# A change to a kernel

A Trainium2 kernel in raw Bass. Each change is traced through the code before it is run; then its result is given, and at the end why.

## The inputs

From the reference program:

~~~python
D_MODEL = 1024
BATCH = 1
SEQ = 128
DEPTH = 1
DEC_BATCH = 1
DEC_SEQ = 512
PAST_LEN = 128
GRID_W = 64
EPS = 1e-6
FOURIER_GROUPS = 8
FOURIER_GROUP_DIM = 128
FOURIER_DIM = FOURIER_GROUPS * FOURIER_GROUP_DIM
D_INNER = 2 * D_MODEL
HEAD_DIM = 64
N_HEADS = D_INNER // HEAD_DIM
N_GROUPS = 4
HEADS_PER_GROUP = N_HEADS // N_GROUPS
D_STATE = 128
GN = N_GROUPS * D_STATE
CONV_DIM = D_INNER + 2 * GN
CONV_W = 5
CHUNK = 128
COL_Z = FOURIER_DIM
COL_XBC = COL_Z + D_INNER
COL_DT = COL_XBC + CONV_DIM
COL_GATE = COL_DT + 2 * N_HEADS
D_IN_PROJ = COL_GATE + 2 * D_MODEL
PEER_HEADS = 8
N_KEYS = 128
N_EXPERTS = N_KEYS * N_KEYS
D_KEY = 256
HALF_KEY = D_KEY // 2
TOPK = 16
TOKEN_BLOCK = 128
kernel_name = 'hybrid_fnet_ssd_peer_diffusion_step'
_drawn_inputs = setup_inputs
def setup_inputs(seed: int = 0) -> dict:
    key = jax.random.key(seed)
    ks = jax.random.split(key, 32)
    f32 = jnp.float32
    nrm = lambda k, shape, s: jax.random.normal(k, shape, f32) * s
    dt0 = jnp.exp(jax.random.uniform(ks[14], (DEPTH, 2, N_HEADS), f32, np.log(1e-3), np.log(1e-1)))
    return {
        'x_prompt': nrm(ks[0], (BATCH, SEQ, D_MODEL), 1.0),
        'x_sample': nrm(ks[1], (DEC_BATCH, DEC_SEQ, D_MODEL), 1.0),
        'state_ssd': nrm(ks[2], (DEC_BATCH, DEPTH, 2, N_HEADS, HEAD_DIM, D_STATE), 0.1),
        'c': nrm(ks[3], (DEC_BATCH, D_MODEL), 1.0),
        'c_ctx': nrm(ks[4], (D_MODEL,), 1.0),
        'w_ada': nrm(ks[5], (DEPTH, D_MODEL, 6 * D_MODEL), 0.3 * D_MODEL ** -0.5),
        'b_ada': nrm(ks[6], (DEPTH, 6 * D_MODEL), 0.02),
        'norm_mix_pre': 1.0 + nrm(ks[7], (DEPTH, D_MODEL), 0.02),
        'norm_mix_post': 1.0 + nrm(ks[8], (DEPTH, D_MODEL), 0.02),
        'norm_ffn_pre': 1.0 + nrm(ks[9], (DEPTH, D_MODEL), 0.02),
        'norm_ffn_post': 1.0 + nrm(ks[10], (DEPTH, D_MODEL), 0.02),
        'w_in': nrm(ks[11], (DEPTH, D_MODEL, D_IN_PROJ), D_MODEL ** -0.5),
        'w_conv': nrm(ks[12], (DEPTH, CONV_W, CONV_DIM), CONV_W ** -0.5),
        'b_conv': nrm(ks[13], (DEPTH, CONV_DIM), 0.02),
        'a_log': jnp.log(jax.random.uniform(ks[15], (DEPTH, 2, N_HEADS), f32, 1.0, 16.0)),
        'dt_bias': dt0 + jnp.log(-jnp.expm1(-dt0)),
        'd_skip': 1.0 + nrm(ks[16], (DEPTH, 2, N_HEADS), 0.1),
        'ssd_norm': 1.0 + nrm(ks[17], (DEPTH, D_INNER), 0.02),
        'w_fourier': nrm(ks[18], (DEPTH, FOURIER_DIM, D_MODEL), FOURIER_DIM ** -0.5),
        'w_ssd_out': nrm(ks[19], (DEPTH, D_INNER, D_MODEL), D_INNER ** -0.5),
        'w_out': nrm(ks[20], (DEPTH, D_MODEL, D_MODEL), D_MODEL ** -0.5),
        'peer_query': nrm(ks[21], (DEPTH, D_MODEL, PEER_HEADS * D_KEY), D_MODEL ** -0.5),
        'peer_sub_keys': nrm(ks[22], (DEPTH, PEER_HEADS, 2, N_KEYS, HALF_KEY), HALF_KEY ** -0.5),
        'peer_u': nrm(ks[23], (DEPTH, N_EXPERTS, D_MODEL), D_MODEL ** -0.5),
        'peer_v': nrm(ks[24], (DEPTH, N_EXPERTS, D_MODEL), D_MODEL ** -0.5),
    }
def setup_inputs(seed=0):
    import zlib
    import numpy as np
    out = dict(_drawn_inputs(seed))
    spreads = {}
    factors = {'state_ssd': 3.555,
     'norm_mix_post': 4.766,
     'norm_ffn_post': 8.0,
     'd_skip': 2.868,
     'ssd_norm': 4.597}
    for name, (base, spread) in spreads.items():
        noise = np.random.default_rng([zlib.crc32(name.encode()), seed]).standard_normal(out[name].shape)
        drawn = base * np.exp(spread * noise) if base else spread * noise
        out[name] = __import__('jax').numpy.asarray(drawn.astype(out[name].dtype))
    for name, factor in factors.items():
        out[name] = (out[name] * factor).astype(out[name].dtype)
    return out
~~~

## The kernel

This version passes the check below. Parts that the changes do not touch are left out, as marked.

~~~python
from contextlib import ExitStack, contextmanager
import numpy as np
import concourse.bass as bass
from concourse import mybir
from concourse.bass import ds
F32 = mybir.dt.float32
BF16 = mybir.dt.bfloat16
U32 = mybir.dt.uint32
I32 = mybir.dt.int32
ACT = mybir.ActivationFunctionType
ALU = mybir.AluOpType
AX = mybir.AxisListType
P = 128
D = 1024
# ... lines 15 to 21 left out
DI = HEADS * HD
# ... lines 23 to 28 left out
PH, TOPK, NKEY = 8, 16, 128
# ... lines 30 to 69 left out
for n_, t_ in enumerate(WO_ORDER):
# ... lines 71 to 73 left out
for n_, t_ in enumerate(WO_ORDER):
# ... lines 75 to 79 left out
def unit_user(n):
    half, pair = (n % 4, n // 4) if n < 8 else divmod(n, 2)
# ... lines 82 to 86 left out
CSTEPS = PH * TOPK + LEAD
# ... lines 88 to 92 left out
    at, done, s = {}, 0, 0
    places = [(name, i) for name in WITH if name[:2] != "WO" for i in range(4)]
    for name, i in places + [(name, i) for i in range(4) for name in ("WO0", "WO1")]:
        at[name, i] = []
# ... lines 97 to 102 left out
PICKS = PH * TOPK
APART, WHOLE = (1, 2), (3, 4)
GATHERED = 3 * PICKS
APART_LEAD = 40
V_ROWS, U_ROWS, LATE_ROWS = (0, 1, 2, 3), (4, 5, 6, 7), (6, 7, 8, 9)
def row_slot(kind, k):
    j = k - PICKS
# ... lines 110 to 115 left out
ROW_ORDER = ([row for j in range(PICKS + LEAD) for row in [("u", j)] * (j < PICKS) + [("v", j - LEAD)] * (j >= LEAD)]
             + [row for j in range(2 * PICKS + APART_LEAD)
                for row in [("u", PICKS + j)] * (j < 2 * PICKS) + [("v", PICKS + j - APART_LEAD)] * (j >= APART_LEAD)])
def turns(slots):
    seen, number, before = {}, [], []
    for k, slot in enumerate(slots):
# ... lines 122 to 124 left out
    return number, before
ROW_TURN, ROW_BEFORE = turns([row_slot(kind, k) for kind, k in ROW_ORDER])
ROW_NUMBER = {row: n for n, row in enumerate(ROW_ORDER)}
ASTEPS = 2 * PICKS + APART_LEAD
# ... lines 129 to 141 stand in the diff
SECOND_ORDER = list(range(HALF))
NSLOT = 6
BLOCKS = ([("u", i) for i in FIRST_ORDER]
          + [blk for i in SECOND_ORDER for blk in (("v", i), ("u", HALF + i))]
          + [("v", HALF + i) for i in SECOND_ORDER])
B_SLOT = ([n % NSLOT for n in range(HALF)] + [n % NSLOT for n in range(2 * HALF)] + [n % NSLOT for n in range(HALF)])
B_TURN, B_BEFORE = turns(B_SLOT)
B_NUMBER = {blk: n for n, blk in enumerate(BLOCKS)}
U_ORDER = FIRST_ORDER + [HALF + i for i in SECOND_ORDER]
S_NUMBER = {i: n for n, i in enumerate(U_ORDER)}
def after_step(n):
    return 16 * n + 24
# ... lines 154 to 159 stand in the diff
    for n in range(2 * PH):
        step = after_step(n)
        if step + 8 < START_1:
            where = ("first", GATES_FIRST[n])
        elif step < START_BETWEEN:
            where = ("build", max(0, step - START_1) * UNITS // sum(APART_BUILD))
        elif step < START_LAST:
            where = ("between", (step - START_BETWEEN) * HALF // APART_BETWEEN)
        else:
            where = ("last",)
        at.setdefault(where, []).append(PH + n)
    return at
APART_GATES = gates_of_apart()
GROUPS, IN_GROUP = 8, 2 * P // 8
CHUNK = 4
MULT_LAG = 20
def mults_at():
    at = {}
    for n in range(HALF):
# ... lines 179 to 185 stand in the diff
BESIDE = {2: 3, 5: 4, 8: 5}
THIRDS = (0, 3, 6, KT)
COPY_AT = {u + 1: i for u, i in BESIDE.items()}
# ... lines 189 to 211 left out
    def __call__(self, ins, wait=None):
# ... lines 213 to 220 left out
        start, before = self.n, self.marks
# ... lines 222 to 226 left out
def layer_kernel(nc, a, outs):
    y_out, st_out = outs
    with ExitStack() as ctx:
# ... lines 230 to 233 left out
        bank = [ctx.enter_context(nc.psum_tensor(f"bank{i}", [P, 512], F32)) for i in range(8)]
        shp = sb("shape_consts", [P, 7, P])
        sel = sb("sel_sb", [P, HEADS])
        ident, tri, ones = shp[:, 0, :], [shp[:, 1, :], shp[:, 2, :]], shp[:, 3, :]
# ... lines 238 to 257 left out
        def at(kb, n):
            o = int(kb * KB)
            assert o + n <= 200 * KB, (kb, n)
            return arena[:, o:o + n]
# ... lines 262 to 295 left out
        Us = [at(kb, NT * 512).rearrange("p (t c) -> p t c", t=NT) for kb in (92, 119.5)]
# ... lines 297 to 304 left out
        yTl = [at(kb, 4 * LAT).rearrange("p (k t) -> p k t", k=4) for kb in (158, 54, 64, 74)]
# ... lines 306 to 315 left out
        rows = [[at(kb, D) for kb in two] for two in ((92, 84), (96, 88), (106, 158), (131.25, 162))]
        h2Tc = at(102, KT * P).rearrange("p (k t) -> p k t", k=KT)
        h2a = at(178, 2 * D).rearrange("p (t c) -> p t c", t=2)
        h2Tp = [at(kb, KT * 2 * P).rearrange("p (k t) -> p k t", k=KT) for kb in (52, 150)]
# ... lines 320 to 340 left out
        def row(kind, t):
            return rows[kind][1 if t else 0]
        score_w = at(76, 2 * 16 * P).rearrange("p (t n) -> p t n", t=2)
        score_a = [at(kb, 2 * P) for kb in (*range(142, 150), *range(158, 162), 127.25, 128.25, 129.25, 130.25)]
        rowbuf = [at(kb, D) for kb in (166, 170, 174, 186, 92, 96, 190, 194, 110, 114)]
        pv_c, pv_a = at(135.25, D), [at(16, D), at(178, D)]
        tables_c = [at(125.75 + 0.5 * i, PICKS) for i in range(3)]
        tables_a = [at(kb, 2 * PICKS) for kb in (198, 199, 108)]
# ... lines 349 to 360 stand in the diff
        blocks = [at(20 + 4 * i, D) for i in range(NSLOT)]
        Aw = at(44, HALF * 2 * P).rearrange("p (i t) -> p i t", i=HALF)
        def entries(which, n, count=1):
            first = PICKS
# ... lines 365 to 381 left out
        iota = shp[:, 6, :]
        S = {}
        def s(name):
            if name not in S:
                S[name] = sem(name)
            return S[name]
        NAMES = ("consts_in cond_in cond_rows_in cond_rows_ready x_in pos_in w_free ada_free ada_dots ada_dots_2 cond_rows_2_in cond_rows_2_ready dtT_full dtT_out tr_act tm_full tm_free tr_full tr_free cond_ready ada_rows ada_done coef_ready "
                 "identb_ready x_ready ssq1 var1 std1 xn_ready wdt_in dt_full nega v_ready softp dA_ready cs_full "
                 "tmc_ready exps_ready tabs_ready ch_full ch_free conv_done silu_done cb_full cb_done h0_in "
                 "xd_ready st_full st_free cst_out eb_ready dAg_ready e_full e_done m_done yo_full y_full csb_ready csT_full csT_ready "
# ... lines 392 to 398 stand in the diff
        w_in = [sem("w_slot0_in"), sem("w_slot1_in")]
        ada_in = [sem(f"ada_slot{i}_in") for i in range(4)]
        dot_in = [sem(f"dot_slot{i}_in") for i in range(DOT_SLOTS)]
        dot_2_in = [sem(f"late_dot_slot{i}_in") for i in range(DOT_SLOTS)]
        row_in = [sem(f"row_slot{i}_in") for i in range(10)]
# ... lines 404 to 409 stand in the diff
        CONSTS = ["shp", "sel", "ada_b", "norms", "ssd_norm", "conv_w", "conv_b", "a_log", "dt_bias", "d_skip"]
        def wait_alone(eng, semaphore, value):
            eng.wait_ge(semaphore, value)
# ... lines 413 to 415 left out
        def _(sp):
# ... lines 417 to 428 left out
            for i, name in enumerate(("a_log", "dt_bias", "d_skip")):
# ... lines 430 to 526 left out
            def block_free(n):
# ... lines 528 to 533 left out
                if kind == "u":
                    sp.wait_ge(s("s_full"), S_NUMBER[i] + 1)
                else:
                    sp.wait_ge(s("av_done"), i + 1)
            def load_block(n):
                kind, i = BLOCKS[n]
                block_free(n)
                if HALF <= n < HALF + NSLOT and B_SLOT[n] >= 4:
                    sp.wait_ge(s("g_full"), UNITS)
                src = a["peer_ut"][i] if kind == "u" else a["peer_v"][NKEY * i:NKEY * i + NKEY, :]
# ... lines 544 to 549 stand in the diff
                    load_block(HALF)
                    load_block(HALF + 1)
                sp.wait_ge(s("gs_staged"), (IN_GROUP // UNIT) * (q + 1))
                sp.dma_start(gates_far[q], staged[q % 2].rearrange("p i t -> p (i t)")).then_inc(staged_out[q % 2], 16)
            sp.wait_ge(staged_out[1], 8 * GROUPS)
            for n in range(HALF + 2, len(BLOCKS)):
                load_block(n)
            sp.wait_ge(s("out_done"), 16 * NT)
            sp.wait_ge(s("cst_out"), NG * 32 + 16)
        @block.tensor
        def _(pe):
            for nm in ("y_full",):
                pe.nop().then_inc(s(nm), 1)
            mm = nc.tensor.matmul
# ... lines 564 to 566 left out
            def ada_rows(n):
# ... lines 568 to 571 left out
                for k in range(KT):
                    last = mm(bank[n % 2][0:2, :], cond[:, k, :], w[:, k, :], start=(k == 0), stop=(k == KT - 1))
                last.then_inc(s("ada_free"), 1)
            def turn_ada(b, first, end):
                pe.wait_ge(s("ada_rows"), end // 4)
                for m in range(first, end):
                    last = nc.tensor.transpose(bank[b][:, 2 * (m - first):2 * (m - first) + 2], adar[0:2, m * P:(m + 1) * P],
                                               ident[0:2, 0:2])
# ... lines 580 to 584 left out
            def transpose_unit(u, blocks, bk=None):
# ... lines 586 to 591 left out
                for i, blk in enumerate(blocks):
                    last = nc.tensor.transpose(b[:, i * P:(i + 1) * P], blk, ident)
# ... lines 594 to 642 left out
            mm(bank[0][:, 0:320], ones, dA.rearrange("p t h -> p (t h)"), start=True, stop=True).then_inc(s("cs_full"), 1)
# ... lines 644 to 660 left out
            def scan_group(g, overlap):
# ... lines 662 to 678 left out
                for k, (d, c) in enumerate(STATES):
# ... lines 680 to 684 left out
                    mm(bank[k % 2][:, :], Btok[:, c, :], xd[:, k, :], start=True, stop=True).then_inc(s("st_full"), 1)
# ... lines 686 to 877 left out
            def out_of_tile(t):
                for j in range(2):
# ... lines 880 to 883 left out
                    for k in range(KT):
                        last = mm(bank[q % 5][:, :], rows_of(k), w[:, k, :], start=(k == 0), stop=(k == KT - 1))
# ... lines 886 to 896 left out
            def queries(half, pair):
# ... lines 898 to 904 left out
                for k in range(KT):
                    last = mm(bank[n % 4][:, 0:2 * P], w[:, k, c0:c0 + P], h2Tp[1 - pair][:, k, :],
                              start=(k == 0), stop=(k == KT - 1))
                last.then_inc(s("fq_full"), 1)
            def scores(h):
                for pair in range(2):
# ... lines 911 to 913 left out
                    for t in range(2):
                        for i in range(2):
                            last = mm(bank[4 + (2 * h + pair) % 4][:, (2 * t + i) * P:(2 * t + i + 1) * P],
# ... lines 917 to 931 left out
            for half in range(4, 2 * PH):
# ... lines 933 to 936 left out
            scores(PH - 1)
            def s_block(i):
                n, number = S_NUMBER[i], B_NUMBER["u", i]
                pe.wait_ge(b_in[B_SLOT[number]], 16 * B_TURN[number])
                if n >= 2:
                    pe.wait_ge(s("s_out"), n - 1)
                ut = blocks[B_SLOT[number]].rearrange("p (k j) -> p k j", k=KT)
                for k in range(KT):
                    last = mm(bank[4 + n % 2][:, 0:2 * P], ut[:, k, :], h2Tp[1][:, k, :], start=(k == 0), stop=(k == KT - 1))
# ... lines 946 to 963 stand in the diff
                number = B_NUMBER["v", i]
                pe.wait_ge(b_in[B_SLOT[number]], 16 * B_TURN[number])
                if i >= HALF:
                    pe.wait_ge(s("gm_done"), i - HALF + 1)
                v = blocks[B_SLOT[number]]
                for t in range(2):
                    for half in range(2):
                        last = mm(bank[2 * t + half][:, :], Aw[:, i % HALF, t * P:t * P + P], v[:, 512 * half:512 * half + 512],
                                  start=(i == 0), stop=(i == NKEY - 1), skip_group_check=True)
                last.then_inc(s("av_done"), 1)
# ... lines 974 to 983 stand in the diff
            for i in SECOND_ORDER:
                v_block(i)
                s_block(HALF + i)
            for i in SECOND_ORDER:
                v_block(HALF + i)
        @block.scalar
        def _(act):
# ... lines 991 to 994 left out
            def take_ada(n):
                act.wait_ge(s("ada_free"), n + 1)
                A(adar[0:2, 512 * n:512 * n + 512], bank[n % 2][0:2, :], ACT.Copy).then_inc(s("ada_rows"), 1)
# ... lines 998 to 1009 left out
            for t in range(NT):
                who, u = 1 if t else 0, T_NORM1 + 2 * t + 1
                act.wait_ge(s("tr_full"), u + 1)
                for i in range(4):
                    k = 4 + i
                    last = A(hT[:, k, t * P:(t + 1) * P], bank[6][:, i * P:(i + 1) * P], ACT.Identity,
                             scale=scl[:, 0, k, who:who + 1], bias=mod[:, SH1 * 8 + k, who:who + 1])
# ... lines 1017 to 1020 left out
            A(dtT[0:64, 0:512], bank[7][0:64, :], ACT.Copy)
            A(dtT[0:64, 512:TOK], bank[4][0:64, 0:P], ACT.Copy).then_inc(s("dtT_out"), 1)
            act.wait_ge(s("consts_in"), 16 * len(CONSTS))
            A(hrow[:, 0, :], hrow[:, 0, :], ACT.Exp).then_inc(s("nega"), 1)
            def into_cin(g, i):
# ... lines 1026 to 1029 left out
                A(cin[:, i % 2, 2:130], narrow[:, 0:P], ACT.Copy)
                A(cin[:, i % 2, 134:646], wide[:, :], ACT.Copy).then_inc(s("ch_free"), 1)
# ... lines 1032 to 1054 left out
            def take_fourier(q):
# ... lines 1056 to 1059 left out
                A(Us[j][:, t, :], bank[2 + q % 2][:, :], ACT.Copy).then_inc(s("tm_free"), 1)
            def scan_exps(g, overlap):
# ... lines 1062 to 1071 left out
                A(cbT[:, 4, :], bank[7][:, 0:P], ACT.Copy).then_inc(s("cb_done"), 1)
# ... lines 1073 to 1152 left out
            def turned(u, dst, j):
                act.wait_ge(s("tr_full"), u + 1)
                for i in range(4):
                    last = A(dst[:, i, :], bank[5 + u % 2][:, i * P:(i + 1) * P], ACT.Copy,
                             scale=ssdn[:, 4 * j + i:4 * j + i + 1])
# ... lines 1158 to 1163 left out
            def take_turned(u, dst):
                act.wait_ge(s("tr_full"), u + 1)
                A(dst, bank[5 + u % 2][:, :].rearrange("p (k t) -> p k t", k=4), ACT.Copy).then_inc(s("tr_free"), 1)
            def take_rows(u, kinds, who):
                for kind in kinds:
                    for h in range(2):
                        act.wait_ge(s("row_full"), u + 1)
                        A(rows[kind][who][:, 512 * h:512 * h + 512], bank[6 + h][:, :], ACT.Copy).then_inc(s("row_free"), 1)
# ... lines 1172 to 1179 left out
            def take_odd(f):
# ... lines 1181 to 1183 left out
                A(odds[f % 2], bank[f % 2][:, EVEN:LAT], ACT.Copy).then_inc(s("d2_act"), 1)
            for f in range(KT):
# ... lines 1186 to 1188 left out
                A(Pq[:, f % 2, 0:LAT], bank[5 + f % 2][:, :], ACT.Copy).then_inc(s("d1_act"), 1)
# ... lines 1190 to 1223 left out
            for j in range(4):
                act.wait_ge(s("ch_full"), 6 * NG + j + 1)
                A(qTc[:, 4 * j:4 * j + 4, :], bank[j % 2][:, :].rearrange("p (i t) -> p i t", i=4),
                  ACT.Copy).then_inc(s("ch_free"), 1)
            for u in range(4):
                act.wait_ge(s("sc_full"), u + 1)
                A(score_c[:, 512 * u:512 * u + 512], bank[(2, 3, 4, 7)[u]][:, :], ACT.Copy).then_inc(s("sc_free"), 1)
# ... lines 1231 to 1248 left out
            act.wait_ge(s("topk_done"), PH)
# ... lines 1250 to 1261 left out
            def take_h2(n):
                t = WO_ORDER[n]
                for h in range(2):
                    u = T_HL + 2 * n + h
                    act.wait_ge(s("tr_full"), u + 1)
                    A(h2Tp[t // 2 - (t % 2 == 0)][:, 4 * h:4 * h + 4, (t + 1) % 2 * P:((t + 1) % 2 + 1) * P],
                      bank[5 + u % 2][:, :].rearrange("p (k t) -> p k t", k=4), ACT.Copy).then_inc(s("tr_free"), 1)
# ... lines 1269 to 1281 left out
            def take_queries(half, pairs=(0, 1)):
                for pair in pairs:
# ... lines 1284 to 1287 left out
                    A(qTl[n % 8], bank[n % 4][:, 0:2 * P], ACT.Copy).then_inc(s("fq_out"), 1)
            def take_scores(h):
                act.wait_ge(s("fs_full"), 2 * h + 1)
                A(score_w[:, :, 256 * h:256 * h + 256], bank[4 + (2 * h) % 4][:, :].rearrange("p (t n) -> p t n", t=2),
                  ACT.Copy).then_inc(s("fs_out"), 1)
                act.wait_ge(s("fs_full"), 2 * h + 2)
                for t in range(2):
                    last = A(score_a[PH * t + h], bank[4 + (2 * h + 1) % 4][:, 256 * t:256 * t + 256], ACT.Copy)
                last.then_inc(s("fs_out"), 1)
            def tile_norm(n, src, out):
                ch(A(out, src, ACT.Square, accum_out=pstat[:, n, 0:1]))
                A(pstat[:, n, 1:2], pstat[:, n, 0:1], ACT.Sqrt, bias=eps[:], scale=1.0 / D).then_inc(s("pv_done"), 1)
            yv = y_out.rearrange("(t p) c -> p t c", p=P)
            def store(t, turn):
                act.wait_ge(s("out_ready"), turn)
                nc.scalar.dma_start(yv[:, t, :], x1(t)).then_inc(s("out_done"), 16)
            late = list(range(GATES_DONE, PH))
# ... lines 1305 to 1314 left out
            for half in range(4, 2 * PH):
# ... lines 1316 to 1318 left out
            take_scores(PH - 1)
            def take_s(n, i):
                act.wait_ge(s("s_full"), n + 1)
                if i >= HALF:
                    act.wait_ge(s("av_done"), i - HALF + 1)
                elif i == 32:
                    act.wait_ge(s("topw_done"), 2 * PH)
                elif i == 48:
                    act.wait_ge(s("u_used"), PICKS + 30)
                A(Aw[:, i % HALF, :], bank[4 + n % 2][:, 0:2 * P], ACT.Gelu_apprx_tanh).then_inc(s("s_out"), 1)
            for n, i in enumerate(FIRST_ORDER):
                take_s(n, i)
                if n == 8:
                    act.wait_ge(s("vc_used"), PICKS)
                    tile_norm(0, pv_c, h2c)
                if n == 24:
# ... lines 1335 to 1370 stand in the diff
                take_s(HALF + n, HALF + i)
                for item in APART_GATES.get(("between", n), []):
                    gates(item)
            for n, item in enumerate(APART_GATES.get(("last",), [])):
                gates(item)
                if n == 0:
                    act.wait_ge(s("vc_used"), 2 * PICKS)
                    act.wait_ge(s("topk_done"), NORM_TOPS)
# ... lines 1379 to 1382 left out
            act.wait_ge(s("topk_done"), 3 * PH)
            for t in range(2):
# ... lines 1385 to 1389 left out
                A(pstat[:, 3 + t, 1:2], pstat[:, 3 + t, 0:1], ACT.Identity, bias=pstat[:, 3 + t, 2:3]).then_inc(s("pv_done"), 1)
            for t in range(2):
                act.wait_ge(s("pv_done"), 3 + t)
                A(pstat[:, 3 + t, 3:4], pstat[:, 3 + t, 1:2], ACT.Sqrt, bias=eps[:], scale=1.0 / D).then_inc(s("pv_done"), 1)
            store(3, 3)
            store(4, 4)
            act.wait_ge(s("vc_used"), 3 * PICKS)
# ... lines 1397 to 1400 left out
        def _(pool):
# ... lines 1402 to 1407 left out
            with pool.Fori(0, NG) as g:
# ... lines 1409 to 1411 left out
                for k, (d, c) in enumerate(STATES):
                    if k < 4:
                        wait_alone(pool, s("tr_free"), g * XB_UNITS + T_XB + TURN.index(c) + 1)
                    TT(xd[:, k, :].rearrange("p (r w) -> p r w", r=HG), x8[c],
                       dtd[:, c, ds(g * HG + 32 * d, HG)].unsqueeze(2).broadcast_to([P, HG, HD]),
                       ALU.mult).then_inc(s("xd_ready"), 1)
                def decay_dt(u):
                    c, hq = divmod(u, 2)
                    wait_alone(pool, s("e_done"), g * 20 + 2 * u + 2)
                    eb = Ee[:, 2 * (u % 2) + 1]
                    TT(eb, eb, dt_[:, c, ds(g * HG + 32 + 4 * hq, 4)].unsqueeze(2).broadcast_to([P, 4, P]),
                       ALU.mult).then_inc(s("eb_ready"), 1)
                def x_skip(c):
                    wait_alone(pool, s("y_free"), g * NT + c + 1)
                    TT(xD.rearrange("p (r w) -> p r w", r=HG), x8[c],
                       dsum[:, ds(g * HG, HG)].unsqueeze(2).broadcast_to([P, HG, HD]),
# ... lines 1428 to 1439 left out
            def row_free(kind, k):
                before = ROW_BEFORE[ROW_NUMBER[kind, k]]
                if before is not None:
                    kind_before, k_before = ROW_ORDER[before]
                    pool.wait_ge(s("u_used" if kind_before == "u" else "vc_used"), k_before + 1)
# ... lines 1445 to 1457 left out
            for j in range(CSTEPS):
                if j < PICKS:
                    if j % TOPK == 0:
                        pool.wait_ge(s("topk_done"), j // TOPK + 1)
# ... lines 1462 to 1467 left out
            def rows_of_apart(n):
                for _ in range(n):
# ... lines 1470 to 1472 left out
                    if j < 2 * PICKS:
                        if j % TOPK == 0:
                            pool.wait_ge(s("topk_done"), PH + j // TOPK + 1)
                        if j == 32:
                            pool.wait_ge(s("out_done"), 16)
# ... lines 1478 to 1486 left out
            def gate_block(n):
                pool.wait_ge(s("s_out"), HALF + n + 1)
                pool.wait_ge(gates_sem[n // CHUNK % 2], 16 * (n // CHUNK // 2 + 1))
                part = Aw[:, n, :].rearrange("p (g t) -> p g t", g=GROUPS)
                TT(part, part, gates_in[n // CHUNK % 2][:, :, n % CHUNK, :], ALU.mult).then_inc(s("gm_done"), 1)
# ... lines 1492 to 1504 left out
        def _(dve):
# ... lines 1506 to 1748 left out
            def top(*items):
# ... lines 1750 to 1775 left out
                if t in WHOLE:
                    V.tensor_reduce(ij_all[:, :, TOPK * h:TOPK * h + TOPK], e4, AX.X, ALU.add).then_inc(s("topw_done"), n)
                else:
                    ch(V.tensor_reduce(flat(picks), e4, AX.X, ALU.add))
                    half = picks[:, 0:n * TOPK], picks[:, n * TOPK:2 * n * TOPK]
                    STT(entries(IDX, items[0] * TOPK, n * TOPK), half[0], float(NKEY), half[1],
                        ALU.mult, ALU.add).then_inc(s("topk_done"), n)
            def u_dot(k):
# ... lines 1784 to 1787 left out
                V.tensor_tensor_reduce(out=rowbuf[slot], in0=rowbuf[slot], in1=h2c if item < PH else h2a[:, item // PH - 1, :],
                                       scale=1.0, scalar=0.0, op0=ALU.mult, op1=ALU.add, accum_out=to).then_inc(s("u_used"), 1)
# ... lines 1790 to 1798 left out
            def v_add(k):
# ... lines 1800 to 1802 left out
                if k % PICKS == 0:
                    TS(pv, rowbuf[slot], w, None, ALU.mult).then_inc(s("vc_used"), 1)
                else:
                    dve.wait_ge(s("vc_used"), k)
                    STT(pv, rowbuf[slot], w, pv, ALU.mult, ALU.add).then_inc(s("vc_used"), 1)
# ... lines 1808 to 1905 left out
            for n, t in enumerate(WO_ORDER):
# ... lines 1907 to 1911 left out
            def apart_steps(n):
                for _ in range(n):
# ... lines 1914 to 1916 left out
                    if j < 2 * PICKS:
                        u_dot(PICKS + j)
                    if j >= APART_LEAD:
                        if j % TOPK == APART_LEAD % TOPK:
                            weights(PH + (j - APART_LEAD) // TOPK)
                        v_add(PICKS + j - APART_LEAD)
                    if j in APART_TOP_AT:
                        if APART_TOP_AT[j][0] == NORM_TOPS - PH:
                            dve.wait_ge(s("pv_done"), 2)
                        top(*(PH + n for n in APART_TOP_AT[j]))
# ... lines 1927 to 1930 left out
            def result(t, pv, gain, done, n):
                dve.wait_ge(s("pv_done"), done)
                ch(V.reciprocal(pstat[:, n, 2:3], pstat[:, n, 1:2]))
                ch(STT(pv, pv, pstat[:, n, 2:3], gain, ALU.mult, ALU.mult))
                TT(x1(t), pv, x1(t), ALU.add).then_inc(s("out_ready"), 1)
            def results_whole():
                for t in WHOLE:
                    dve.wait_ge(s("pv_done"), 2 + t)
                    ch(V.reciprocal(pstat[:, t, 2:3], pstat[:, t, 3:4]))
                    for half in range(2):
                        part = slice(512 * half, 512 * half + 512)
                        ch(STT(pv_a[0][:, part], bank[2 * (t - 3) + half][:, :], pstat[:, t, 2:3], row(3, 1)[:, part],
                               ALU.mult, ALU.mult))
                    TT(x1(t), pv_a[0], x1(t), ALU.add).then_inc(s("out_ready"), 1)
            def weigh_whole():
                dve.wait_ge(s("ew_done"), 1)
                by_head = d_w.rearrange("p t (h k) -> p (t h) k", h=PH)
# ... lines 1948 to 1978 stand in the diff
                context_steps(CTX_BESIDE[h])
                if h in APART_TOP_BESIDE:
                    top(*(PH + n for n in APART_TOP_BESIDE[h]))
# ... lines 1982 to 1991 stand in the diff
def shape_constants():
    f = np.float32
    i = np.arange(P)
    shp = np.zeros((P, 7, P), f)
    shp[:, 0] = np.eye(P)
# ... lines 1997 to 2000 left out
    sel = np.where((i[:, None] < 96) & (i[:, None] % HEADS == np.arange(HEADS)[None, :]), -1.0, 0.0).astype(f)
    shp[:, 4] = np.where(i[:, None] <= i[None, :], 0, NEG)
    shp[:, 5] = np.where(i[:, None] >= i[None, :], 0, NEG)
    ang = 2 * np.pi * ((i[:, None] * i[None, :]) % P) / P
    chm = np.stack([np.cos(ang), np.sin(ang), -np.sin(ang)], 1) / np.sqrt(P)
    l = np.arange(LAT)
    angl = 2 * np.pi * ((l[:, None] * l[None, :]) % LAT) / LAT
    quarter = D // 4
    omega = (1.0 / (f(10000.0) ** (np.arange(quarter, dtype=f) / f(quarter)))).astype(f)
    ar = (l // 64).astype(f)[:, None] * omega
    ac = (l % 64).astype(f)[:, None] * omega
# ... lines 2012 to 2021 stand in the diff
    out["w_ada_t"] = i["w_ada"][0][:, FIRST_DOT * P:48 * P].T
    out["ada_b"] = cols(i["b_ada"][0], 48)
    out["norms"] = np.stack([cols(i[n][0], KT) for n in
                             ("norm_mix_pre", "norm_mix_post", "norm_ffn_pre", "norm_ffn_post")], 1)
    out["ssd_norm"] = cols(i["ssd_norm"][0], 16)
    out["conv_w"] = i["w_conv"][0].reshape(TAPS, 24, P).transpose(2, 1, 0)
    out["conv_b"] = cols(i["b_conv"][0], 24)
    for n in ("a_log", "dt_bias", "d_skip"):
        out[n] = i[n].reshape(2 * HEADS)
    out["state"] = i["state_ssd"][0, 0].reshape(2, DI, P).transpose(0, 2, 1)
# ... lines 2032 to 2034 left out
    out["keys"] = i["peer_sub_keys"][0].reshape(16, P, P).transpose(2, 0, 1)
    out["peer_u"], out["peer_v"] = i["peer_u"][0], i["peer_v"][0]
    out["peer_ut"] = i["peer_u"][0].reshape(NKEY, NKEY, KT, P).transpose(0, 3, 2, 1).reshape(NKEY, P, KT * NKEY)
    return {k: np.ascontiguousarray(v) for k, v in out.items()}
def kernel(**inputs):
# ... lines 2040 to 2043 left out
    args = {k: nc.dram_tensor(f"in_{k}", v.shape, mybir.dt.from_np(v.dtype), kind="ExternalInput").ap()
            for k, v in arrays.items()}
    outs = (nc.dram_tensor("y_out", (TOK, D), F32, kind="ExternalOutput").ap(),
            nc.dram_tensor("state_out", (2, P, DI), F32, kind="ExternalOutput").ap())
    layer_kernel(nc, args, outs)
    r = run_bass_kernel_spmd(nc, [{f"in_{k}": v for k, v in arrays.items()}], core_ids=[0]).results[0]
    y, st = np.asarray(r["y_out"]), np.asarray(r["state_out"])
    return (y[0:P].reshape(1, P, D), y[P:].reshape(1, LAT, D),
            np.ascontiguousarray(st.transpose(0, 2, 1)).reshape(1, 1, 2, HEADS, HD, P))
~~~

## The check

Each version is built for the chip and then run in the instruction-level simulator with its race detector on. The run must end, and the outputs must be finite and agree with the reference within bounds. A version can fail by a data race, a semaphore race, a deadlock, NaN or inf, wrong values, a read of memory that it has not written, or a refusal by the build. The simulator fills memory that was never written with NaN and refuses most reads of bytes that still belong to an earlier tile. The race detector takes semaphore waits and drains, with what follows from them, as order. Queue order serves between TensorE's matmuls and transposes, except in the row-tile case below; on another engine it does not order a compute instruction's write after an earlier compute instruction's read, whatever the distance. It also counts as data races, when nothing orders them, two engines on one PSUM bank and 32-partition quadrant, reads included; two matmuls from different row tiles of one tiling mode into one bank and quadrant; and two Pool instructions in which different Q7 cores both read or both write the same 16 partitions, the cores being counted from each operand's start partition. A wait on an engine's compute instruction covers its earlier compute instructions. Most reads of SBUF or PSUM bytes last written under another tensor's name are refused, padding included.

## Change 1, to the kernel above

~~~diff
--- before.py
+++ after.py
@@ -129,13 +129,16 @@
 CTX_BESIDE = (5, 5, 5, 5, 0, 0, 0, 0)
 APART_BESIDE = (0, 0, 0, 0, 8, 8, 8, 8)
 APART_TOP_BESIDE = {2: (0, 1), 6: (2, 3)}
-APART_TOP_AT = {16 * n - (7 if n == 6 else 14): (n, n + 1) for n in range(4, 2 * PH, 2)}
-APART_EARLY = 42
+APART_EARLY = 24
 SOFTMAX_AT = 8
 UNITS = 64
 UNIT = 4
-HOTS = 4
-APART_BUILD = [int(u % 4 == 2 and u < 60) for u in range(UNITS)]
+HOTS = 2
+IN_TABLE = 16
+FEATURES = 6
+CODE_ROWS = FEATURES * IN_TABLE + 2
+IN_BUILD = 38
+APART_BUILD = [(u + 1) * IN_BUILD // UNITS - u * IN_BUILD // UNITS for u in range(UNITS)]
 APART_BETWEEN = 104
 HALF = NKEY // 2
 FIRST_ORDER = list(range(0, 32)) + list(range(56, 64)) + list(range(32, 56))
@@ -154,6 +157,7 @@
 START_1 = sum(APART_BESIDE) + APART_EARLY
 START_BETWEEN = START_1 + sum(APART_BUILD)
 START_LAST = START_BETWEEN + APART_BETWEEN
+APART_TOP_AT = {42 if n == 4 else START_BETWEEN if n == 6 else 16 * n - 14: (n, n + 1) for n in range(4, 2 * PH, 2)}
 GATES_FIRST = (28, 36, 51)
 def gates_of_apart():
     at = {}
@@ -179,7 +183,8 @@
         at.setdefault(START_BETWEEN + (MULT_LAG + n) * APART_BETWEEN // HALF, []).append(n)
     return at
 MULTS_AT = mults_at()
-GATE_BANKS = (6, 7, 0, 1, 2, 3)
+GATE_BANKS = (6, 7, 0, 1)
+CODE_BANKS = ((4, 5), (2, 3))
 NORM_STEP = max(PICKS + APART_LEAD, START_LAST)
 NORM_TOPS = PH + min(pair[0] for j, pair in APART_TOP_AT.items() if j > NORM_STEP)
 RESULT_1_AT = NORM_STEP + 8
@@ -349,12 +354,13 @@
         ij_w = [at(kb, 2 * PICKS).rearrange("p (t n) -> p t n", t=2) for kb in (139.25, 140.25)]
         ij_all = at(139.25, 4 * PICKS).rearrange("p (g n) -> p g n", g=4)
         d_w = at(109, 2 * PICKS).rearrange("p (t n) -> p t n", t=2)
-        turned_w = at(131.25, 3 * 2 * P).rearrange("p (w t) -> p w t", w=3)
-        hot_i = [at(kb, UNIT * P).rearrange("p (t i) -> p t i", t=UNIT) for kb in (134.25, 136.25, 118, 120)]
-        iotas = at(123, UNIT * P // 2).bitcast(BF16).rearrange("p (i t) -> p i t", t=UNIT)
-        turned_i = turned_w[:, 0, 0:P].bitcast(BF16)
-        ones_i = [at(kb, UNIT * P // 2).bitcast(BF16).rearrange("p (i t) -> p i t", t=UNIT) for kb in (138.25, 139.25, 140.25, 122)]
-        hot_j = [at(36 + 2 * i, UNIT * P).rearrange("p (t j) -> p t j", t=UNIT) for i in range(HOTS)]
+        turned_w = at(131.25, 2 * P)
+        features = at(132.25, FEATURES * P).bitcast(BF16).rearrange("p (t f k) -> p t f k", t=2, f=FEATURES)
+        squares = at(135.25, 4 * PICKS)
+        code_lhs = at(139.25, IN_TABLE * P // 2).bitcast(BF16).rearrange("p (n k) -> p n k", n=IN_TABLE)
+        code_rhs = [at(kb, IN_TABLE * P // 2).bitcast(BF16).rearrange("p (g c) -> p g c", c=UNIT * P) for kb in (40, 143.25)]
+        hot_i = [at(kb, UNIT * P).rearrange("p (t i) -> p t i", t=UNIT) for kb in (132.25, 134.25)]
+        hot_j = [at(36 + 2 * i, UNIT * P) for i in range(HOTS)]
         staged = [at(20 + 8 * i, HALF * IN_GROUP).rearrange("p (i t) -> p i t", i=HALF) for i in range(2)]
         gates_in = [at(131.25 + 4 * i, GROUPS * CHUNK * IN_GROUP).rearrange("p (g i t) -> p g i t", g=GROUPS, i=CHUNK)
                     for i in range(2)]
@@ -392,7 +398,7 @@
                  "y_free xD_ready d1_full d1_act d1_dve d2_act d2_full d2_free chm_in posm_in gt_used "
                  "sq_done var std rstdy row_full row_free x1c_in x1_in pos1_in x1_done h2_ready "
                  "keys_in keys_l_in fq_full fq_out fs_full fs_out sc_full sc_free topk_done topw_done ge_done w_done u_used "
-                 "vc_used pv_done out_ready out_done ew_done gw_done tw_full tw_out ieq_done ihot_done jhot_done "
+                 "vc_used pv_done out_ready out_done ew_done gw_done tw_full tw_out squares_done high_done features_done features_far code_in d_full hots_done "
                  "g_full g_done gs_staged gm_done s_full s_out av_done dve act waited")
         for nm in NAMES.split():
             s(nm)
@@ -404,6 +410,7 @@
         staged_out = [sem(f"staged_slot{i}_out") for i in range(2)]
         gates_sem = [sem(f"gates_slot{i}_in") for i in range(2)]
         b_in = [sem(f"block_slot{i}_in") for i in range(NSLOT)]
+        features_far = nc.dram_tensor("features_far", (P, 2, FEATURES, P), BF16).ap()
         gates_far = nc.dram_tensor("gates_far", (GROUPS, P, HALF * IN_GROUP), F32).ap()
         block = ctx.enter_context(nc.Block())
         win = a["w_in"].rearrange("(k p) n -> p k n", p=P)
@@ -544,6 +551,19 @@
                 sp.dma_start(blocks[B_SLOT[n]], src).then_inc(b_in[B_SLOT[n]], 16)
             for n in range(HALF):
                 load_block(n)
+            sp.wait_ge(s("features_done"), 1)
+            sp.dma_start(features_far, features).then_inc(s("features_far"), 16)
+            half_rhs = IN_TABLE * P // 2
+            sp.wait_ge(s("s_full"), max(n + 1 for n in range(HALF) if B_SLOT[n] == 5))
+            sp.dma_start(at(40, half_rhs)[0:CODE_ROWS], a["code"][:, 0:half_rhs]).then_inc(s("code_in"), 16)
+            sp.wait_ge(s("topk_done"), PH + 6)
+            sp.dma_start(at(143.25, half_rhs)[0:CODE_ROWS], a["code"][:, half_rhs:2 * half_rhs]).then_inc(s("code_in"), 16)
+            sp.dma_start(at(139.25, half_rhs)[CODE_ROWS - 2:CODE_ROWS], a["code"][CODE_ROWS - 2:, 2 * half_rhs:]).then_inc(s("code_in"), 16)
+            sp.wait_ge(s("features_far"), 16)
+            by_token = features_far.rearrange("(m g) t f k -> f g t m k", g=IN_TABLE)
+            for f in range(FEATURES):
+                sp.dma_start(code_lhs[IN_TABLE * f:IN_TABLE * f + IN_TABLE].rearrange("g (t m) k -> g t m k", t=2),
+                             by_token[f]).then_inc(s("code_in"), 16)
             for q in range(GROUPS):
                 if q == GROUPS - 1:
                     sp.wait_ge(staged_out[0], 8 * GROUPS)
@@ -946,18 +966,24 @@
                 last.then_inc(s("s_full"), 1)
             def turn_tables():
                 pe.wait_ge(s("gw_done"), 1)
-                for w, table in enumerate((ij_w[0], ij_w[1], d_w)):
-                    for t in range(2):
-                        last = nc.tensor.transpose(bank[6 + w // 2][:, (2 * w + t) % 4 * P:((2 * w + t) % 4 + 1) * P],
-                                                   table[:, t, :], ident)
+                for t in range(2):
+                    last = nc.tensor.transpose(bank[7][:, t * P:(t + 1) * P], d_w[:, t, :], ident)
                 last.then_inc(s("tw_full"), 1)
+            def compare_unit(u):
+                if u >= 2:
+                    pe.wait_ge(s("hots_done"), u - 1)
+                table, group = divmod(UNIT * u, IN_TABLE)
+                for b, rhs in zip(CODE_BANKS[u % 2], code_rhs):
+                    last = mm(bank[b][:, :], code_lhs[0:CODE_ROWS, table, :], rhs[0:CODE_ROWS, group // UNIT, :],
+                              start=True, stop=True)
+                last.then_inc(s("d_full"), 1)
             def build_unit(u):
-                pe.wait_ge(s("ihot_done"), u + 1)
-                pe.wait_ge(s("jhot_done"), u + 1)
-                if u >= 6:
-                    pe.wait_ge(s("gs_staged"), u - 5)
+                pe.wait_ge(s("hots_done"), u + 1)
+                if u >= 4:
+                    pe.wait_ge(s("g_done"), u - 3)
+                    pe.wait_ge(s("gs_staged"), u - 3)
                 for t in range(UNIT):
-                    last = mm(bank[GATE_BANKS[u % 6]][:, P * t:P * t + P], hot_j[u % HOTS][:, t, :],
+                    last = mm(bank[GATE_BANKS[u % 4]][:, P * t:P * t + P], hot_j[u % HOTS][:, P * t:P * t + P],
                               hot_i[u % HOTS][:, t, :], start=True, stop=True)
                 last.then_inc(s("g_full"), 1)
             def v_block(i):
@@ -974,10 +1000,15 @@
             pe.wait_ge(s("fs_out"), 2 * PH)
             for n, i in enumerate(FIRST_ORDER):
                 s_block(i)
-                if n == 46:
-                    turn_tables()
+            turn_tables()
+            pe.wait_ge(s("code_in"), 16 * (3 + FEATURES))
+            pe.wait_ge(s("s_out"), HALF)
+            compare_unit(0)
+            compare_unit(1)
             pe.wait_ge(s("tw_out"), 1)
             for u in range(UNITS):
+                if u + 2 < UNITS:
+                    compare_unit(u + 2)
                 build_unit(u)
             pe.wait_ge(s("g_done"), UNITS)
             pe.wait_ge(s("gs_staged"), UNITS)
@@ -1335,36 +1366,41 @@
                     store(0, 1)
                 if n == 31:
                     act.wait_ge(s("topw_done"), 2 * PH)
-                    A(iotas, iota.unsqueeze(2).broadcast_to([P, P, UNIT]), ACT.Copy)
+                    ij = ij_all.rearrange("p (w t) k -> p w t k", w=2)
+                    by_index = features.rearrange("p t (w c) k -> p w t c k", w=2)
+                    A(by_index[:, :, :, 0, :], ij, ACT.Copy)
                     A(d_w, d_w, ACT.Exp).then_inc(s("ew_done"), 1)
+                    act.wait_ge(s("squares_done"), 1)
+                    A(by_index[:, :, :, 1, :], squares.rearrange("p (w t k) -> p w t k", w=2, t=2), ACT.Copy).then_inc(s("high_done"), 1)
                 for item in APART_GATES.get(("first", n), []):
                     gates(item)
-                if n == 48:
-                    act.wait_ge(s("tw_full"), 1)
-                    A(turned_i, bank[6][:, 0:2 * P], ACT.Copy)
-                    A(turned_w[:, 1, :], bank[6][:, 2 * P:], ACT.Copy)
-                    A(turned_w[:, 2, :], bank[7][:, 0:2 * P], ACT.Copy).then_inc(s("tw_out"), 1)
+            act.wait_ge(s("tw_full"), 1)
+            act.wait_ge(s("features_far"), 16)
+            A(turned_w, bank[7][:, 0:2 * P], ACT.Copy).then_inc(s("tw_out"), 1)
             act.wait_ge(s("tw_out"), 1)
             def take_gates(u):
                 first = UNIT * u % IN_GROUP
                 if not first and u * UNIT >= 2 * IN_GROUP:
                     act.wait_ge(staged_out[u * UNIT // IN_GROUP % 2], 16 * (u * UNIT // IN_GROUP // 2))
-                act.wait_ge(s("g_done"), u + 1)
+                act.wait_ge(s("g_full"), u + 1)
                 A(staged[u * UNIT // IN_GROUP % 2][:, :, first:first + UNIT],
-                  bank[GATE_BANKS[u % 6]][:, :].rearrange("p (t i) -> p i t", t=UNIT)[:, HALF:, :],
+                  bank[GATE_BANKS[u % 4]][:, :].rearrange("p (t i) -> p i t", t=UNIT)[:, HALF:, :],
                   ACT.Copy).then_inc(s("gs_staged"), 1)
-            def weigh_i(u):
-                act.wait_ge(s("ieq_done"), u + 1)
+            def hots(u):
+                act.wait_ge(s("d_full"), u + 1)
+                if u >= HOTS:
+                    act.wait_ge(s("g_full"), u - HOTS + 1)
+                of_i, of_j = (bank[b] for b in CODE_BANKS[u % 2])
                 for t in range(UNIT):
-                    last = A(hot_i[u % HOTS][:, t, :], ones_i[u % HOTS][:, :, t], ACT.Copy,
-                             scale=turned_w[:, 2, UNIT * u + t:UNIT * u + t + 1])
-                last.then_inc(s("ihot_done"), 1)
+                    A(hot_i[u % HOTS][:, t, :], of_i[:, P * t:P * t + P], ACT.Relu,
+                      scale=turned_w[:, UNIT * u + t:UNIT * u + t + 1])
+                A(hot_j[u % HOTS], of_j[:, :], ACT.Relu).then_inc(s("hots_done"), 1)
             for u in range(HOTS):
-                weigh_i(u)
+                hots(u)
             for u in range(UNITS):
                 take_gates(u)
                 if u + HOTS < UNITS:
-                    weigh_i(u + HOTS)
+                    hots(u + HOTS)
                 for item in APART_GATES.get(("build", u), []):
                     gates(item)
             for n, i in enumerate(SECOND_ORDER):
@@ -1948,31 +1984,17 @@
                 ch(V.tensor_reduce(sums_w, by_head, AX.X, ALU.add))
                 ch(V.reciprocal(sums_w, sums_w))
                 TT(by_head, by_head, sums_w.unsqueeze(2).broadcast_to([P, 2 * PH, TOPK]), ALU.mult).then_inc(s("gw_done"), 1)
-            def equal(u):
-                if u >= HOTS:
-                    dve.wait_ge(s("g_full"), u - HOTS + 1)
-                TT(ones_i[u % HOTS], iotas, turned_i[:, UNIT * u:UNIT * u + UNIT].unsqueeze(1).broadcast_to([P, P, UNIT]),
-                   ALU.is_equal).then_inc(s("ieq_done"), 1)
-                if u < HOTS:
-                    dve.wait_ge(s("s_full"), max(n + 1 for n in range(HALF) if B_SLOT[n] >= 4))
-                TT(hot_j[u % HOTS], iota.unsqueeze(1).broadcast_to([P, UNIT, P]),
-                   turned_w[:, 1, UNIT * u:UNIT * u + UNIT].unsqueeze(2).broadcast_to([P, UNIT, P]),
-                   ALU.is_equal).then_inc(s("jhot_done"), 1)
             def gate_unit(u):
                 dve.wait_ge(s("g_full"), u + 1)
                 if u == 0:
                     dve.wait_ge(s("s_out"), HALF)
                 part = Aw[:, :, UNIT * u:UNIT * u + UNIT]
-                TT(part, part, bank[GATE_BANKS[u % 6]][:, :].rearrange("p (t i) -> p i t", t=UNIT)[:, 0:HALF, :],
+                TT(part, part, bank[GATE_BANKS[u % 4]][:, :].rearrange("p (t i) -> p i t", t=UNIT)[:, 0:HALF, :],
                    ALU.mult).then_inc(s("g_done"), 1)
             def build():
-                for u in range(HOTS):
-                    equal(u)
                 for u in range(UNITS):
                     apart_steps(APART_BUILD[u])
                     gate_unit(u)
-                    if u + HOTS < UNITS:
-                        equal(u + HOTS)
             context_steps(8)
             for h in range(PH):
                 top(3 * PH + h, 4 * PH + h)
@@ -1982,10 +2004,16 @@
                 if h == 6:
                     result(0, pv_c, row(3, 0), 1, 0)
                 apart_steps(APART_BESIDE[h])
+            dve.wait_ge(s("topw_done"), 2 * PH)
+            all_ij = ij_all.rearrange("p g k -> p (g k)")
+            TT(squares, all_ij, all_ij, ALU.mult).then_inc(s("squares_done"), 1)
             apart_steps(SOFTMAX_AT)
             weigh_whole()
+            dve.wait_ge(s("high_done"), 1)
+            by_index = features.rearrange("p t (w c) k -> p w t c k", w=2)
+            TT(by_index[:, :, :, 2, :], squares.rearrange("p (w t k) -> p w t k", w=2, t=2), by_index[:, :, :, 1, :],
+               ALU.subtract).then_inc(s("features_done"), 1)
             apart_steps(APART_EARLY - SOFTMAX_AT)
-            dve.wait_ge(s("tw_out"), 1)
             build()
             apart_steps(ASTEPS)
             result(2, pv_a[1], row(3, 1), 7, 2)
@@ -2012,10 +2040,26 @@
     pos = np.concatenate([np.sin(ar), np.cos(ar), np.sin(ac), np.cos(ac)], -1)
     return {"shp": shp, "sel": sel, "chm": chm.astype(f), "posm": (np.concatenate([np.cos(angl)[:, :EVEN], np.sin(angl)[:, 1:EVEN - 1]], 1) / np.sqrt(LAT)).astype(f),
             "pos": pos.astype(f)}
+def code_table():
+    f = np.float32
+    x = np.arange(P)
+    high = -((x * x) // P) * P
+    rows = np.stack([2 * x, -np.ones(P), -np.ones(P)])
+    of = np.zeros((2, CODE_ROWS, IN_TABLE, P), f)
+    for w in range(2):
+        for c in range(3):
+            for g in range(IN_TABLE):
+                of[w, IN_TABLE * (3 * w + c) + g, g] = rows[c]
+        of[w, CODE_ROWS - 2], of[w, CODE_ROWS - 1] = high, 1 - x * x - high
+    ones = np.ones((CODE_ROWS, IN_TABLE * P), f)
+    table = np.concatenate([of[0].reshape(CODE_ROWS, -1), of[1].reshape(CODE_ROWS, -1), ones], 1)
+    bits = table.view(np.uint32) >> 16
+    return (bits[:, 0::2] | (bits[:, 1::2] << 16)).astype(np.uint32).view(f)
 def layout(i):
     cols = lambda v, n: np.ascontiguousarray(np.asarray(v).reshape(n, P).T)
     i = {k: np.asarray(v) for k, v in i.items()}
     out = dict(shape_constants())
+    out["code"] = code_table()
     out["x"] = np.concatenate([i["x_prompt"][0], i["x_sample"][0]], 0)
     out["cond"] = np.stack([cols(i["c_ctx"], KT), cols(i["c"][0], KT)], -1)
     out["cond_rows"] = np.concatenate([i["c_ctx"].reshape(D), i["c"][0].reshape(D)])
~~~

### Trace

1. The diff, hunk by hunk.
- Constants: `APART_EARLY` 24, `HOTS` 2, `CODE_ROWS` = 6·16+2 = 98, `APART_BUILD` spreads 38 steps over 64 units.
- `APART_TOP_AT` moves, with keys 42 and `START_BETWEEN`.
- `GATE_BANKS` (6,7,0,1), new `CODE_BANKS` ((4,5),(2,3)).
- Arena: `turned_w`, `features`, `squares`, `code_lhs`, `code_rhs`, `hot_i`, `hot_j` placed anew.
- Semaphores: `ieq_done`, `ihot_done`, `jhot_done` go; seven new names.
- DRAM tensor `features_far`.
- SP: store of `features`, three code loads, six loads into `code_lhs` on `code_in`.
- PE: `turn_tables` turns only `d_w` into bank 7; new `compare_unit`; `build_unit` on `hots_done`, `u % 4`.
- PE order: turn after the loop, two compares, then compare u+2 and build u.
- ACT: features copies; `turned_w` copy; `take_gates` waits `g_full` instead of `g_done`; `hots` replaces `weigh_i`.
- DVE: `equal` removed; `squares`, low part of features; the `tw_out` wait removed.
- Host: `code_table`.

2. Schedule numbers. `START_1` = 32+24 = 56; `sum(APART_BUILD)` = 38; `START_BETWEEN` = 94; `START_LAST` = 198. Before: 74+15 = 89 and 193. `APART_TOP_AT` keys become 42, 94, 114, 146, 178, 210. `after_step` 24, 40 give 32 and 48 < 56, so two items use `GATES_FIRST`, inside its length 3. Step 56 goes to ("build", 0), 72 to 16·64//38 = 26, 88 to 32·64//38 = 53. `NORM_STEP` = max(168, 198) = 198, and key 210 > 198 keeps the `min` non-empty.

3. Bytes, in KiB of four-byte elements. `turned_w` 131.25–132.25; `features` 768 words, 132.25–135.25; `squares` 135.25–137.25; `code_lhs` 139.25–143.25; `code_rhs` 40–44 and 143.25–147.25; `hot_i` 132.25–136.25; `hot_j` 36–40. `hot_i` lies over `features` and `squares`. Is it written too early? ACT passes `act.wait_ge(s("features_far"), 16)` before `hots(0)`; that store followed `features_done`, which DVE raises after its last read of `squares`. The wait closes it.

4. `code_lhs` over `ij_all` (139.25–141.25) and `score_a` (142 upward). ACT reads `ij` before `high_done`; DVE waits for `high_done` before `features_done`, and SP waits for `features_done` first. `score_a[PH*t+h]` with heads up to the sixth item covers 142–148, and `sp.wait_ge(s("topk_done"), PH + 6)` stands before the loads to 143.25 and 139.25. Those items come from tops (0,1), (2,3) and step 42, which DVE reaches before `build()` (step 56). Slots 142–147 are items 0–5, so 147.25 ends inside slot 147–148, item 5; the wait covers it. Slot 5 of `blocks` is 40–44, and the load there follows the `s_full` wait for its last user.

5. Operand legality. The compare is bf16 by bf16, K = 98 partitions from 0, output 128 × 512 fp32, one bank. `table` = 4u//16 runs 0..15, `group // UNIT` 0..3, matching `code_rhs` [4, 512]. DMA targets start at partitions 0, 16, ... 80 and 96; the code array is 98 × 3072 words, split 1024 three times. `code_in` gets 3+6 DMAs, and PE waits for the whole 144. Rows 0–95 and 96–97 of `code_lhs` are all written before the read.

6. Values. The sum is 2x·i − hi(i²) − lo(i²) + high + (1 − x² − high) = 1 − (x−i)². 2x ≤ 254, `high` a multiple of 128 up to 16128, and the remainder under 128 in size are exact in bf16; lo(i²) is at most 32 in size. Relu yields the one-hot, and a positive `scale` keeps it. The arithmetic holds.

7. The code banks. `compare_unit(0)` writes banks 4, 5 after `s_out` ≥ 64, so ACT's Gelu reads of banks 4 and 5 are done. `compare_unit(u)` for u ≥ 2 waits `hots_done` ≥ u−1, that is `hots(u-2)`, the last reader of the same pair. For u = 2: ≥ 1; for u = 63: ≥ 62. `hots(u)` waits `d_full` ≥ u+1 and `g_full` ≥ u−1 before overwriting `hot_i[u % 2]`, last read by `build_unit(u-2)`. Both directions are covered.

8. Deadlock in the build loop? PE at u = 0 issues `compare_unit(2)` (needs `hots(0)`), then `build_unit(0)`. ACT runs `hots(0)`, `hots(1)`, `take_gates(0)` (needs `g_full` 1), `hots(2)` (needs `d_full` 3, `g_full` 1). At u = 30 PE needs `hots_done` ≥ 31, raised after `take_gates(28)`, which needs only build 28. `build_unit(4)` needs `g_done` ≥ 1 and `gs_staged` ≥ 1, both reachable. The body of `gates` and the waits of `weights` and `u_dot` are left out, so their part is not traced; the printed waits form no cycle.

9. Writes into the gate banks. `build_unit(u)` reuses the bank of u−4 and now waits for both readers, `g_done` ≥ u−3 and `gs_staged` ≥ u−3. `build_unit(1)` writes bank 7 after `pe.wait_ge(s("tw_out"), 1)`, so the copy of the turned table is finished. Write after read is safe here.

10. The two readers of a gate bank. DVE `gate_unit(u)`: `dve.wait_ge(s("g_full"), u + 1)`, then a TT reading `bank[GATE_BANKS[u % 4]]` columns i in 0:64 on all 128 partitions. ACT `take_gates(u)`: formerly `act.wait_ge(s("g_done"), u + 1)`, which put it after DVE's read; now `act.wait_ge(s("g_full"), u + 1)`, then a copy from the same bank, i in 64:128, all 128 partitions. Does another wait order them? For u = 0 (bank 6): DVE waits `g_full` ≥ 1 and `s_out` ≥ 64, which covers ACT only up to the last `take_s`. ACT before `take_gates(0)` waits `tw_out`, `d_full` 1 and 2, `g_full` 1; PE had waited on `g_done` for none of these, since that wait begins at u = 4. `g_done` 1 is raised by the very read in question, and ACT does not see it. For u = 30 (bank 0): `g_full` 31 implies `g_done` ≥ 27 only, and `d_full` 32 implies less. For u = 63: `g_done` ≥ 60. DVE never waits on `gs_staged`. `apart_steps(0 or 1)` in front could only wait on `gates` items, which ACT issues after `take_gates(0)`, and `APART_BUILD[0]` = 0 anyway. So both reads are released by one increment.

11. Is read against read a fault? The Trainium skill, page "PSUM — Partial Sum Buffer", states that ScalarE and VectorE reading one bank and quadrant at once collide, even on disjoint columns. The check counts two engines on one bank and quadrant as a race, reads included. The pair in step 10 meets that definition in all four quadrants.

12. Remaining places. The removed `dve.wait_ge(s("tw_out"), 1)` guarded DVE reads of `turned_w`, which went with `equal`. The `s_full` wait for slot 4 (36–40) went too; `hot_j` is written after `d_full`, which follows every first-half `s_block` on PE, so it stays ordered. The waits before `compare_unit(1)` on banks 2, 3 include `fs_out` ≥ 16.

13. Weighing. The unordered ACT and DVE reads of the gate bank lack an ordering edge on every schedule, first at u = 0 on bank 6. A hang or overlap through the unseen `gates` and `weights` lines is only possible. The expected first failure is a data race, a PSUM bank conflict between `take_gates(0)` and `gate_unit(0)`.

Verdict before the run: it fails with a data race (chance of passing: 4 in 100).

### Result

The version failed with a data race.

~~~text
PsumBankConflict: PSUM bank conflict (core 0): DVE READ(bank6) and the earlier Activation READ(bank6) both use PSUM bank 6, partitions 0-31, and nothing orders them: the earlier instruction is Activation instruction #901 and engine DVE is only synchronized with Activation instructions through #895.
Prior Instruction I-8336 : ACT Activation wait:S[g_full]>=1 out=[dt.float32@arena_set+5120:[[51200, 128], [32, 64], [1, 4]]] in=[dt.float32@bank6_set+64:[[512, 128], [1, 64], [128, 4]], 0, 1, 0] func=ActivationFunctionType.Copy  update:S[gs_staged]++1
Current Instruction I-16364 : DVE TensorTensor wait:S[s_out]>=64 out=[dt.float32@arena_set+11264:[[51200, 128], [256, 64], [1, 4]]] in=[dt.float32@arena_set+11264:[[51200, 128], [256, 64], [1, 4]], dt.float32@bank6_set:[[512, 128], [1, 64], [128, 4]]] op=AluOpType.mult  update:S[g_done]++1
~~~

## Trying a fix

Step 10 found it: Activation #901, released by g_full 1, and DVE's TensorTensor both read bank 6, while DVE is synchronized only through #895. While both engines read the same bank and quadrants, the repair must order the readers; restoring take_gates' g_done wait does so for every unit and all four gate banks.

~~~diff
--- before.py
+++ after.py
@@ -1383,5 +1383,5 @@
                 if not first and u * UNIT >= 2 * IN_GROUP:
                     act.wait_ge(staged_out[u * UNIT // IN_GROUP % 2], 16 * (u * UNIT // IN_GROUP // 2))
-                act.wait_ge(s("g_full"), u + 1)
+                act.wait_ge(s("g_done"), u + 1)
                 A(staged[u * UNIT // IN_GROUP % 2][:, :, first:first + UNIT],
                   bank[GATE_BANKS[u % 4]][:, :].rearrange("p (t i) -> p i t", t=UNIT)[:, HALF:, :],
~~~

The wait for g_done u + 1 covers DVE's read of the same bank, and PE still waits for both readers before its fourth-next write. The new risk is a cycle: gate_unit(u) needs only g_full and earlier peer steps, and the gate items at build units 0, 26 and 53 precede their likely uses at steps 72, 88 and 104. A hidden fault in the new arena layout remains possible, but the printed waits cover it. Chance of passing: 85 in 100.

The patched version passed the check.

The pass confirms that restoring the `g_done` wait removes the race and that no other fault shows in the simulator; the patched version was not run on a chip. It cures the fault: ACT's copy of each unit now comes after DVE's multiply on the same bank. Waiting for `gs_staged` in `gate_unit` would order the readers the other way. "needs only g_full and earlier peer steps" omits `s_out` ≥ 64 at u = 0. "the printed waits cover it" and the "likely uses" of the gate items rest in part on left-out lines, which may hold other users of those bytes; the pass bears them out for the simulator only.

## Why change 1 failed

The Trainium skill, page "PSUM — Partial Sum Buffer", gives the rule: two engines may not use one bank and quadrant at once, reads and disjoint columns included. That page reports error status 1004 and mostly wrong read data on trn2, so a run on a chip is expected to go wrong when the reads overlap (not run). Before the change, `g_done` held ACT's copy behind DVE's read.

The trace in hindsight. Step 10 decided it and step 11 gave the rule. Step 10 is false in "covers ACT only up to the last `take_s`": `g_full` ≥ 1 comes from `build_unit(0)`, which waited `hots_done` ≥ 1, so DVE is ordered after `hots(0)`; the five instructions of `hots(1)` and the copy are the six that remain unordered, and the finding stands. Its "which ACT issues after `take_gates(0)`" is also false of the two items that step 2 places by `GATES_FIRST`, which does not matter at u = 0. Step 10's "could only wait on `gates` items" is false as well: the printed `v_add` waits for `vc_used`, which DVE itself raises and which puts DVE behind no read of ACT's; the rest of that sentence rested in part on left-out lines, as did step 12's `fs_out` closure for banks 2 and 3, whose earlier readers are not all printed. Step 8 left the waits of `gates`, `weights` and `u_dot` untraced. The patched version changes one wait of `take_gates`, and its pass settles those places for the simulator only.

To carry over. When a change re-points a consumer's wait from another consumer's done-semaphore to the producer's, check whether two engines among TensorE, ScalarE and VectorE can then access the same PSUM bank and quadrant with nothing that orders them; neither disjoint columns nor both accesses being reads makes that safe.
